# Pre-norm gain: one-row load, spread over the partitions through a K=1 matmul and PSUM, with the start-up order of the engines adapted

A Trainium2 kernel in raw Bass, reviewed for correctness before it was run.

## The reference

~~~python
import math
import jax, jax.numpy as jnp
from jax import lax
import numpy as np
D_MODEL = 1024
BATCH = 1
SEQ = 512
DEPTH = 1
DEC_BATCH = 1
DEC_SEQ = 512
PAST_LEN = 128
GRID_W = 64
QBLK = 128
D_PLE = 256
EPS = 1e-6
H_A = 4
DH_A = 64
W_A = H_A * 2 * DH_A
H_B = 8
KV_B = 2
REP_B = H_B // KV_B
DH_B = 64
W_B = H_B * DH_B
ROPE_THETA = 10000.0
H_C = 8
DH_C = 64
W_C = H_C * DH_C
NA_ROWS = 8
NA_COLS = 16
T5_BUCKETS = 32
T5_MAX_DIST = 128
IN_SIZES = (
    2 * H_A * DH_A, 2 * H_A * DH_A, W_A, W_A,
    W_B, KV_B * DH_B, KV_B * DH_B, W_B,
    W_C, W_C, W_C, W_C,
    3 * D_MODEL,
)
IN_W = sum(IN_SIZES)
kernel_name = "hybrid_diff_gqa_natten_encoder"
def rms_norm(x, g):
    x32 = x.astype(jnp.float32)
    y = x32 * lax.rsqrt(jnp.mean(x32 * x32, axis=-1, keepdims=True) + EPS)
    return (y * g.astype(jnp.float32)).astype(x.dtype)
def to_blocks(t):
    b, s = t.shape[:2]
    return jnp.moveaxis(t.reshape(b, s // QBLK, QBLK, *t.shape[2:]), 1, 0)
def from_blocks(t):
    nb, b, q = t.shape[:3]
    return jnp.moveaxis(t, 0, 1).reshape(b, nb * q, *t.shape[3:])
def t5_bucket(rel):
    nb = T5_BUCKETS // 2
    ret = jnp.where(rel > 0, nb, 0)
    n = jnp.abs(rel)
    max_exact = nb // 2
    nf = jnp.maximum(n, 1).astype(jnp.float32)
    large = max_exact + (jnp.log(nf / max_exact) / math.log(T5_MAX_DIST / max_exact)
                         * (nb - max_exact)).astype(jnp.int32)
    large = jnp.minimum(large, nb - 1)
    return ret + jnp.where(n < max_exact, n, large)
def axial_rope_tables(s):
    t = jnp.arange(s)
    row = (t // GRID_W).astype(jnp.float32)
    col = (t % GRID_W).astype(jnp.float32)
    n_freq = DH_B // 4
    inv = ROPE_THETA ** (-jnp.arange(n_freq, dtype=jnp.float32) / n_freq)
    ang = jnp.stack([row[:, None] * inv, col[:, None] * inv], axis=1)
    ang = jnp.stack([ang, ang], axis=2)
    return jnp.cos(ang), jnp.sin(ang)
def apply_axial_rope(x, cos, sin):
    shp = x.shape
    xr = x.reshape(*shp[:-1], 2, 2, DH_B // 4)
    rot = jnp.stack([-xr[..., 1, :], xr[..., 0, :]], axis=-2)
    c = cos[None, :, None].astype(x.dtype)
    s = sin[None, :, None].astype(x.dtype)
    return (xr * c + rot * s).reshape(shp)
def diff_attention(q, k, v, lam, lambda_init, subln_g, rel_bias):
    b, s = q.shape[:2]
    scale = DH_A ** -0.5
    kpos = jnp.arange(s)
    def block(args):
        qb, bi = args
        qpos = bi * QBLK + jnp.arange(QBLK)
        bias = rel_bias[kpos[None, :] - qpos[:, None] + s - 1]
        bias = jnp.transpose(bias, (2, 3, 0, 1))
        logits = jnp.einsum('bqhmd,bkhmd->bhmqk', qb, k).astype(jnp.float32) * scale + bias
        p = jax.nn.softmax(logits, axis=-1)
        attn = (p[:, :, 0] - lam * p[:, :, 1]).astype(v.dtype)
        return jnp.einsum('bhqk,bkhe->bqhe', attn, v)
    o = from_blocks(lax.map(block, (to_blocks(q), jnp.arange(s // QBLK))))
    o = rms_norm(o, subln_g) * (1.0 - lambda_init)
    return o.reshape(b, s, W_A)
def gqa_attention(q, k, v):
    b, s = q.shape[:2]
    scale = DH_B ** -0.5
    def block(qb):
        logits = jnp.einsum('bqgrd,bkgd->bgrqk', qb, k).astype(jnp.float32) * scale
        p = jax.nn.softmax(logits, axis=-1).astype(v.dtype)
        return jnp.einsum('bgrqk,bkgd->bqgrd', p, v)
    o = from_blocks(lax.map(block, to_blocks(q)))
    return o.reshape(b, s, W_B)
def neighbourhood_attention(q, k, v, rpb):
    b, s = q.shape[:2]
    rows = s // GRID_W
    wr = min(NA_ROWS, rows)
    band = min(wr + QBLK // GRID_W - 1, rows)
    scale = DH_C ** -0.5
    kg = k.reshape(b, rows, GRID_W, H_C, DH_C)
    vg = v.reshape(b, rows, GRID_W, H_C, DH_C)
    kc = jnp.tile(jnp.arange(GRID_W), band)
    kr_off = jnp.repeat(jnp.arange(band), GRID_W)
    def block(args):
        qb, bi = args
        t = bi * QBLK + jnp.arange(QBLK)
        qr = t // GRID_W
        qc = t % GRID_W
        sr = jnp.clip(qr - wr // 2, 0, rows - wr)
        sc = jnp.clip(qc - NA_COLS // 2, 0, GRID_W - NA_COLS)
        b0 = jnp.clip(sr[0], 0, rows - band)
        kb = lax.dynamic_slice_in_dim(kg, b0, band, axis=1).reshape(b, band * GRID_W, H_C, DH_C)
        vb = lax.dynamic_slice_in_dim(vg, b0, band, axis=1).reshape(b, band * GRID_W, H_C, DH_C)
        kr = b0 + kr_off
        mask = ((kr[None] >= sr[:, None]) & (kr[None] < (sr + wr)[:, None])
                & (kc[None] >= sc[:, None]) & (kc[None] < (sc + NA_COLS)[:, None]))
        ri = jnp.clip(kr[None] - qr[:, None] + NA_ROWS - 1, 0, 2 * NA_ROWS - 2)
        ci = jnp.clip(kc[None] - qc[:, None] + NA_COLS - 1, 0, 2 * NA_COLS - 2)
        bias = rpb[:, ri, ci].astype(jnp.float32)
        logits = jnp.einsum('bqhd,bkhd->bhqk', qb, kb).astype(jnp.float32) * scale + bias
        logits = jnp.where(mask, logits, -jnp.inf)
        p = jax.nn.softmax(logits, axis=-1).astype(vb.dtype)
        return jnp.einsum('bhqk,bkhd->bqhd', p, vb)
    o = from_blocks(lax.map(block, (to_blocks(q), jnp.arange(s // QBLK))))
    return o.reshape(b, s, W_C)
def mixer_layer(x, p_i, layer_idx, pre_g, w_in, lam_p, subln_g, qn_g, kn_g, rpb,
                wa, wb, wc, w_out, post_g, w_pe, w_pg, rel_bias, rope_cos, rope_sin):
    b, s, _ = x.shape
    h = rms_norm(x, pre_g)
    u = h @ w_in
    split_points = np.cumsum(IN_SIZES)[:-1].tolist()
    aq, ak, av, ag, bq, bk, bv, bg, cq, ck, cv, cg, mg = jnp.split(u, split_points, axis=-1)
    lambda_init = 0.8 - 0.6 * math.exp(-0.3 * layer_idx)
    lp = lam_p.astype(jnp.float32)
    lam = jnp.exp(jnp.sum(lp[0] * lp[1])) - jnp.exp(jnp.sum(lp[2] * lp[3])) + lambda_init
    ya = diff_attention(aq.reshape(b, s, H_A, 2, DH_A), ak.reshape(b, s, H_A, 2, DH_A),
                        av.reshape(b, s, H_A, 2 * DH_A), lam, lambda_init, subln_g, rel_bias)
    ya = ya * jax.nn.silu(ag)
    qh = apply_axial_rope(rms_norm(bq.reshape(b, s, H_B, DH_B), qn_g), rope_cos, rope_sin)
    kh = apply_axial_rope(rms_norm(bk.reshape(b, s, KV_B, DH_B), kn_g), rope_cos, rope_sin)
    yb = gqa_attention(qh.reshape(b, s, KV_B, REP_B, DH_B), kh, bv.reshape(b, s, KV_B, DH_B))
    yb = yb * jax.nn.silu(bg)
    yc = neighbourhood_attention(cq.reshape(b, s, H_C, DH_C), ck.reshape(b, s, H_C, DH_C),
                                 cv.reshape(b, s, H_C, DH_C), rpb)
    yc = yc * jax.nn.silu(cg)
    gates = jax.nn.sigmoid(mg).reshape(b, s, 3, D_MODEL)
    m = gates[:, :, 0] * (ya @ wa) + gates[:, :, 1] * (yb @ wb) + gates[:, :, 2] * (yc @ wc)
    x = x + rms_norm(m @ w_out, post_g)
    x = x + jax.nn.sigmoid(x @ w_pg) * (p_i @ w_pe)
    return x
def trunk(x, p, t5_table, pre_norm_g, w_in, lambda_qk, subln_g, q_norm_g, k_norm_g, na_rpb,
          w_branch_a, w_branch_b, w_branch_c, w_out, post_norm_g, w_ple_proj, w_ple_gate):
    s = x.shape[1]
    rel = jnp.arange(-(s - 1), s)
    rel_bias = t5_table[t5_bucket(rel)].astype(jnp.float32).reshape(2 * s - 1, H_A, 2)
    rope_cos, rope_sin = axial_rope_tables(s)
    for i in range(DEPTH):
        x = mixer_layer(x, p[i], i, pre_norm_g[i], w_in[i], lambda_qk[i], subln_g[i],
                        q_norm_g[i], k_norm_g[i], na_rpb[i], w_branch_a[i], w_branch_b[i],
                        w_branch_c[i], w_out[i], post_norm_g[i], w_ple_proj[i], w_ple_gate[i],
                        rel_bias, rope_cos, rope_sin)
    return x
def setup_inputs(seed: int = 0) -> dict:
    key = jax.random.key(seed)
    ks = jax.random.split(key, 20)
    f32 = jnp.float32
    def nrm(k, shape, scale):
        return jax.random.normal(k, shape, f32) * scale
    return {
        "x_prompt": nrm(ks[0], (BATCH, SEQ, D_MODEL), 1.0),
        "x_sample": nrm(ks[1], (DEC_BATCH, DEC_SEQ, D_MODEL), 1.0),
        "p_prompt": nrm(ks[2], (DEPTH, BATCH, SEQ, D_PLE), 1.0),
        "p_sample": nrm(ks[3], (DEPTH, DEC_BATCH, DEC_SEQ, D_PLE), 1.0),
        "t5_table": nrm(ks[4], (T5_BUCKETS, 2 * H_A), 0.2),
        "pre_norm_g": 1.0 + nrm(ks[5], (DEPTH, D_MODEL), 0.1),
        "w_in": nrm(ks[6], (DEPTH, D_MODEL, IN_W), D_MODEL ** -0.5),
        "lambda_qk": nrm(ks[7], (DEPTH, 4, DH_A), 0.1),
        "subln_g": 1.0 + nrm(ks[8], (DEPTH, 2 * DH_A), 0.1),
        "q_norm_g": 1.0 + nrm(ks[9], (DEPTH, DH_B), 0.1),
        "k_norm_g": 1.0 + nrm(ks[10], (DEPTH, DH_B), 0.1),
        "na_rpb": nrm(ks[11], (DEPTH, H_C, 2 * NA_ROWS - 1, 2 * NA_COLS - 1), 0.2),
        "w_branch_a": nrm(ks[12], (DEPTH, W_A, D_MODEL), W_A ** -0.5),
        "w_branch_b": nrm(ks[13], (DEPTH, W_B, D_MODEL), W_B ** -0.5),
        "w_branch_c": nrm(ks[14], (DEPTH, W_C, D_MODEL), W_C ** -0.5),
        "w_out": nrm(ks[15], (DEPTH, D_MODEL, D_MODEL), D_MODEL ** -0.5),
        "post_norm_g": 1.0 + nrm(ks[16], (DEPTH, D_MODEL), 0.1),
        "w_ple_proj": nrm(ks[17], (DEPTH, D_PLE, D_MODEL), D_PLE ** -0.5),
        "w_ple_gate": nrm(ks[18], (DEPTH, D_MODEL, D_MODEL), D_MODEL ** -0.5),
    }
def reference(x_prompt, x_sample, p_prompt, p_sample, t5_table, pre_norm_g, w_in, lambda_qk,
              subln_g, q_norm_g, k_norm_g, na_rpb, w_branch_a, w_branch_b, w_branch_c, w_out,
              post_norm_g, w_ple_proj, w_ple_gate):
    y_prompt = trunk(x_prompt, p_prompt, t5_table, pre_norm_g, w_in, lambda_qk, subln_g,
                     q_norm_g, k_norm_g, na_rpb, w_branch_a, w_branch_b, w_branch_c, w_out,
                     post_norm_g, w_ple_proj, w_ple_gate)
    y_sample = trunk(x_sample, p_sample, t5_table, pre_norm_g, w_in, lambda_qk, subln_g,
                     q_norm_g, k_norm_g, na_rpb, w_branch_a, w_branch_b, w_branch_c, w_out,
                     post_norm_g, w_ple_proj, w_ple_gate)
    return (y_prompt, y_sample)
_drawn_inputs = setup_inputs
def setup_inputs(seed=0):
    import zlib
    import numpy as np
    out = dict(_drawn_inputs(seed))
    spreads = {}
    factors = {'q_norm_g': 8.0, 'k_norm_g': 8.0, 'na_rpb': 3.795}
    for name, (base, spread) in spreads.items():
        noise = np.random.default_rng([zlib.crc32(name.encode()), seed]).standard_normal(out[name].shape)
        drawn = base * np.exp(spread * noise) if base else spread * noise
        out[name] = __import__('jax').numpy.asarray(drawn.astype(out[name].dtype))
    for name, factor in factors.items():
        out[name] = (out[name] * factor).astype(out[name].dtype)
    return out
~~~

## The kernel before

This version passed the check below.

Parts that the change does not touch are left out, as marked.

~~~python
import concourse.bass as bass
from concourse import mybir
from contextlib import ExitStack
F32 = mybir.dt.float32
F32R = mybir.dt.float32r
ALU = mybir.AluOpType
ACT = mybir.ActivationFunctionType
AX = mybir.AxisListType
P = 128
D = 1024
KC = D // P
TOK = 1024
TILES = TOK // P
GROUPS = 2
SEQ = TOK // GROUPS
QT = SEQ // P
GRID_W = 64
ROWS = SEQ // GRID_W
CB = P // ROWS
HD = 64
UNITS = 4
D_PLE = 256
T5 = 32
REL = 2 * SEQ - 1
ZW = 16 * 6 + 64 * 7 + 16
WIN = (ROWS - 1) * GRID_W + 48
NBIAS = 7 * P
EPS = 1e-6
LAMBDA_INIT = 0.2
SCALE = HD ** -0.5
NEG = -3.0e38
LEAD = 8
TILES_A = UNITS * TILES
TILES_C = UNITS * TILES
BEFORE_C = 2 * UNITS * TILES
HALVES_A = 4 + TILES_A
BEFORE_B = UNITS * TILES
TILES_B = UNITS * TILES
HALF_GROUPS = UNITS * TILES // 2
B_STAGE = [1, 0, 1, 0, 1, 0, 1, 0]
B_SLOT = [1, 0, 1, 0, 0, 1, 1, 0, 1]
B_BLOCK = [0, 1, 3, 2, 5, 4, 6]
B_N = {("q", 1): 0, ("g", 0): 1, ("g", 1): 2, ("q", 2): 3, ("g", 2): 4, ("q", 3): 5, ("g", 3): 6, ("m", 0): 7,
       ("m", 1): 8}
B_HEAD = [("q", 1, 0, 0, KC)]
B_TABLE = {
# ... lines 47 to 79 left out
B_TAIL = [("m", 1, 1, 3, KC)]
def b_ends(pieces):
    return [(name, unit, g) for name, unit, g, _, end in pieces if end == KC]
B_ENDS = {T: [half for part in B_TABLE[T] for half in b_ends(part)] for T in range(TILES_B)}
B_ORDER = b_ends(B_HEAD) + [half for T in range(TILES_B) for half in B_ENDS[T]] + b_ends(B_TAIL)
B_SPLITS = {0: [2], 4: [3], TILES + 3: [4], TILES + 7: [5], 2 * TILES + 3: [6], 2 * TILES + 7: [7],
            3 * TILES + 3: [8]}
ROPE_AT = {1: 1, TILES + 3: 2, TILES + 4: 3, 2 * TILES + 3: 4, 2 * TILES + 4: 5}
BACK_AT = {TILES * i + 5 + 2 * g: 2 * i + g for i in range(UNITS - 1) for g in range(GROUPS)}
EARLY_CHUNKS = 3
C_KEYS = [(0, 2), (0, 3), (1, 4), (2, 4)]
C_BIAS = [0, 2 * P, 2 * P, 5 * P]
C_PARTS = [(1, 2), (0, 3), (0, 2)]
C_FIRST = [0, 2 * P, 5 * P]
C_LAST_USE = [5, 7, 8]
C_END = {2: ([("m0", 0, 0, 3)], [("m0", 0, 3, 5)]),
# ... lines 96 to 101 left out
N_A = 0
N_KQV = 16
N_MERGE = [19, 42, 74]
PAIRS = [range(1, KC // 2), range(1, KC // 2), range(1, KC // 2 - 1)]
HALF_K = 2 * P
N_B = 35
N_C = 58
N_OUT = 90
EARLY = KC - 2
N_PG = [N_OUT + 2, N_OUT + KC + 4]
N_PE = N_OUT + KC + 2
KEPT = 6
EMBEDS = [(t, 0) for t in range(KEPT)] + [(0, 1), (1, 1), (6, 0), (6, 1), (7, 0), (7, 1)] \
    + [(t, 1) for t in range(2, KEPT)]
FIRST_USE = [EMBEDS.index((t, 0)) for t in range(TILES)]
def build_program(nc, w_qkvg_a, w_qg_b, w_qkvg_c, w_gates, w_branch, w_out, w_pg, w_pe,
# ... lines 118 to 120 left out
    with ExitStack() as ctx:
        def sb(name, shape, dt=F32):
            return ctx.enter_context(nc.sbuf_tensor(name, shape, dt))
        def sb_two_views(name, shape):
            with nc.sbuf_tensor(name + "_plain", shape, F32) as plain:
                pass
            return plain, sb(name, shape, F32R)
        def sem(name):
            return ctx.enter_context(nc.semaphore(name))
# ... lines 130 to 140 left out
        v_lo_plain, v_lo = sb_two_views("v_lo", [P, TILES, 3 * HD])
        vg, vg_r = sb_two_views("vg", [P, TOK])
        pt_hi = sb("pt_hi", [P, 2, QT, SEQ], F32R)
        pt_lo = sb("pt_lo", [P, 2, QT, SEQ], F32R)
        s = sb("s", [P, 2, 2, SEQ])
        tables, tables_r = sb_two_views("tables", [P, 2 * NBIAS + ZW])
# ... lines 147 to 152 left out
        ps = ctx.enter_context(nc.psum_tensor("ps", [P, 8, 512], F32))
        bias = tables[:, 0:2 * NBIAS].rearrange("p (e n) -> p e n", e=2)
        bias_a = [bias] + [m[:, 2 * i:2 * i + 2, :, :].rearrange("p t k q -> p (t k q)")[:, 0:2 * NBIAS]
                           .rearrange("p (e n) -> p e n", e=2) for i in range(1, UNITS)]
        raw = tables[:, 2 * NBIAS:]
        rope_tab = tables[:, 0:1280]
        rope_buf = tables[:, 1280:1280 + TOK]
        lambda_in = s[:, 1, 0, 0:4 * HD]
        neg_half = small[:, 0:1]
        lam = small[:, 1:2]
        subg = small[:, 2:3]
        ones2 = small[:, 4:6]
        lam_sum = small[:, 6:8]
        lam_exp = small[:, 8:10]
        x_ss = small[:, 16:24]
        x_rstd = small[:, 24:32]
        a_ss = small[:, 32:64]
        a_rstd = small[:, 64:96]
        head_ss, head_rstd = small[:, 96:112], small[:, 112:128]
        const_in = sem("const_in")
        gain_in = sem("pre_gain_in")
        warm_ready = sem("warm_tile_ready")
        ident_loaded = sem("ident_in")
        t5_in = sem("t5_table_in")
        first_half = sem("first_halves_done")
        x_in = [sem(f"x_in{i}") for i in range(TILES)]
        lam_summed = sem("lambda_summed")
        lam_exped = sem("lambda_exp")
        f_turned = sem("t5_bias_in_psum")
        f_saved = sem("t5_bias_in_sbuf")
        f_stored = sem("t5_bias_in_dram")
        raw_in = sem("raw_bias_in")
        raw_used = sem("raw_bias_spread")
        bias_ready = sem("bias_ready")
        w_in_slot = [sem("stage0_in"), sem("stage1_in")]
        w_hi_done = sem("w_hi_done")
        w_ready = sem("w_split")
        block_done = sem("block_done")
        half_done = sem("half_block_done")
        qa_hi_done = sem("a_q_hi_done")
# ... lines 193 to 204 left out
        x_pow = sem("x_rstd_ready")
        x_scaled = sem("x_scaled")
        x_turned = sem("x_turned")
        h_hi_done = sem("h_hi_done")
# ... lines 209 to 300 left out
        f32 = lambda ap: ap.bitcast(F32)
        banks = lambda b: ps[:, b:b + 2, :].rearrange("p b n -> p (b n)")
        flat = lambda t: t[:, :, :].rearrange("p a n -> p (a n)")
        x_row = lambda t: m[:, t, :, :].rearrange("p k q -> p (k q)")
        y_row = lambda i: y[:, bass.ds(i, 1), :].rearrange("p a n -> p (a n)")
        s_row = lambda slot: s[:, slot, :, :].rearrange("p e n -> p (e n)")
        m_tile = lambda t: m[:, bass.ds(t, 1), :, :].rearrange("p t k q -> p (t k q)")
        flat4 = lambda t: t[:, :, :, :].rearrange("p a b n -> p (a b n)")
        y_hi, y_lo = flat4(pt_hi), flat4(pt_lo)
        lhs = [(q_hi, q_lo), (k_hi, k_lo)]
        pg_parts = [(y_hi, y_lo), (h_hi[:, 0:4, :].rearrange("p a n -> p (a n)"),
                                   h_lo[:, 0:4, :].rearrange("p a n -> p (a n)"))]
        p_hi, p_lo = flat(v_hi), flat(v_lo)
        x2t = [(hi[:, :], lo[:, :]) for hi, lo in lhs] + [(h_hi[:, k, :], h_lo[:, k, :]) for k in range(4, KC)]
        p_raw = y[:, 2:4, :].rearrange("p a n -> p (a n)")
        o_tile = lambda c: y[:, c, 0:512]
        e_tile = lambda c: vg[:, c * 512:(c + 1) * 512]
        out_early = [y[:, k, :] for k in range(UNITS)] + [vg[:, :], rope_buf]
        warm_tile = pt_hi[:, 0, 0, :]
        FIRST = (KC - 2) * P
        X_BANKS = [2, 6, 0]
        FIRST_BANKS = {("q", 0): 4, ("k", 0): 5, ("q", 1): 0, ("k", 1): 1}
        y_squares = x_row(0)[:, 0:SEQ]
        v_plain = x_row(1)[:, 0:SEQ]
        first_k, first_q, first_v = x_row(2), x_row(3), x_row(4)
        first_side = x_row(6)
        RAW_ROW = [2 * NBIAS + ZW, P]
        raw_c = [raw, spare[:, SEQ:2 * SEQ]]
        RAW_ROW_C = [RAW_ROW, [TOK, P]]
        v_plain_c = spare[:, 0:SEQ]
        def state_half(part, k, g):
            chunks = part.rearrange("p (c n) -> p c n", c=UNITS) if len(part.shape) == 2 else part[:, :, :]
            return chunks[:, 2 * k:2 * k + 2, g * SEQ:(g + 1) * SEQ]
        two = lambda ap: ap.rearrange("p (c n) -> p c n", c=2)
        by_four = lambda ap: ap.rearrange("p (t q) -> p t q", t=QT)
        in_place = {1: (state_half(y_hi, 0, 1), state_half(y_lo, 0, 1)),
                    2: (state_half(y_r, 0, 1), state_half(y_r, 1, 1)),
                    4: (state_half(y_r, 0, 0), state_half(y_r, 1, 0))}
        sums_in_place = {2: state_half(y, 1, 1), 4: state_half(y, 1, 0)}
        first_of = lambda part: part[:, :, :].rearrange("p a n -> p (a n)")[:, 0:TOK]
        T_PARTS = [{**in_place, 3: (two(vg_r[:, :]), two(spare_r[:, :]))},
# ... lines 342 to 344 left out
        T_SUMS = [{**sums_in_place, 3: two(spare[:, :])},
                  {**sums_in_place, 3: two(q_lo_plain[:, :])},
                  {2: two(k_lo_plain[:, :]), 3: two(tables[:, 0:TOK]), 4: two(first_of(v_lo_plain))}]
        T_ORDER = [4, 2, 3, 1]
# ... lines 349 to 433 left out
        def _(sp):
# ... lines 435 to 442 left out
            def load_merge_rest(b):
# ... lines 444 to 455 left out
                        sp.sem_inc(w_in_slot[n % 2], 16)
                        load_w(n + 4 * p + 5, (n + 1) % 2, w_gates[b * KC + 2 * p + 3])
                    else:
                        sp.wait_ge(w_ready, LEAD + n + 14)
                        sp.sem_inc(w_in_slot[(n + 1) % 2], 16)
                        sp.wait_ge(w_ready, LEAD + n + 16)
                if KC // 2 - 1 not in PAIRS[b]:
                    for f in range(2):
                        load_w(n + 14 + f, (n + f) % 2, w_branch[b * KC + 6 + f])
            def load_rope(gain, swapped):
                sp.dma_start(rope_tab[:, 0:512], rope_cos).then_inc(rope_in, 16)
                sp.dma_start(rope_tab[:, 512:1024], rope_sin).then_inc(rope_in, 16)
                sp.dma_start(rope_tab[:, 1024:1152], gain.broadcast_to([P, P])).then_inc(rope_in, 16)
                sp.dma_start(rope_tab[:, 1152:1280], swapped.broadcast_to([P, P])).then_inc(rope_in, 16)
            def load_x(t):
                sp.dma_start(x_row(t), x_tok[t]).then_inc(x_in[t], 16)
            for t in range(2):
                load_x(t)
            sp.dma_start(vg[:, :], pre_g.broadcast_to([P, D])).then_inc(gain_in, 16)
            sp.dma_start(ident[:, :], ident_in).then_inc(ident_loaded, 16)
            for t in range(2, 4):
                load_x(t)
            sp.wait_ge(x_in[2], 16)
            sp.dma_start(tables[0:T5, 0:8], t5_table).then_inc(t5_in, 16)
            sp.dma_start(y[0:T5, 1, :], t5_onehot).then_inc(t5_in, 16)
            load_w(N_A, 0, w_qkvg_a[0])
            for t in range(4, 6):
                load_x(t)
            load_w(N_A + 1, 1, w_qkvg_a[1])
            for t in range(6, TILES):
                load_x(t)
            sp.dma_start(subg, subln_g).then_inc(const_in, 16)
            sp.dma_start(lambda_in, lambda_rows.broadcast_to([P, 4 * HD])).then_inc(const_in, 16)
            sp.dma_start(mask[:, :, :], c_mask).then_inc(const_in, 16)
            sp.wait_ge(f_saved, LEAD + 1)
            sp.dma_start(f_scratch, y[0:8, 0, :]).then_inc(f_stored, 16)
            sp.wait_ge(f_stored, 16)
# ... lines 493 to 550 left out
            sp.wait_ge(out_w_split, LEAD + EARLY)
            sp.dma_start(vg[:, :], post_g.broadcast_to([P, D])).then_inc(g_in, 16)
            for c in range(2):
                sp.dma_start(y[:, c, :], x_tok[c]).then_inc(xr_in[c], 16)
# ... lines 555 to 578 left out
        def _(pool):
            steps = Steps(pool_step)
            def inv_sqrt(dst, src, signal):
                n = src.shape[-1]
                nc.gpsimd.tensor_tensor(dst, src, neg_half.broadcast_to([P, n]), ALU.pow).then_inc(signal, 1)
            for signal in (w_summed, raw_used, bias_ready, x_pow, head_pow, y_pow, r_pow, b_pow, b_added, b_roped, w_ready, pool_step):
                pool.sem_inc(signal, LEAD)
# ... lines 586 to 744 left out
            def out_tile(i, c, last):
# ... lines 746 to 750 left out
                pool.wait_ge(r_var, LEAD + 2 * i + c + 1)
                inv_sqrt(x_rstd[:, c:c + 1], x_ss[:, c:c + 1], r_pow)
            with pool.Fori(0, TILES // 2 - 1) as i:
                for c in range(2):
                    out_tile(i, c, False)
            for c in range(2):
                out_tile(TILES // 2 - 1, c, c == 1)
            for k in range(KC):
                cols = slice(k * 512, (k + 1) * 512)
                split_w(N_PG[1] + k, k % 2, dst=pg_parts[1][1][:, cols], width=512, hi=pg_parts[1][0][:, cols])
        @block.tensor
        def _(pe):
            mm = nc.tensor.matmul
            last = UNITS - 1
            def keep_warm(bank, count):
                for _ in range(count):
                    mm(ps[:, bank, :], warm_tile[:, 0:P], warm_tile, start=True, stop=True)
            pe.wait_ge(warm_ready, 1)
            keep_warm(0, 20)
            for signal in (product_done, f_turned, x_turned, first_half, half_done, va_turned, rope_turned, bh_done, b_turned, b_back, scores, p_turned, p0_turned, mixed,
                           ss_done, spread, r_done, x2_turned, pe_done):
                pe.sem_inc(signal, LEAD)
            pe.sem_inc(turned, LEAD + UNITS)
            pe.sem_inc(block_done, LEAD + N_MERGE[0])
            def project_part(slot, bank, k, first, last):
                for part, (w, h) in enumerate([(w_hi, h_hi), (w_hi, h_lo), (w_lo, h_hi)]):
                    for g in range(GROUPS):
                        done = mm(ps[:, bank + g, :], w[:, slot, k * P:(k + 1) * P],
                                  h[:, k, g * SEQ:(g + 1) * SEQ],
                                  start=first and part == 0, stop=last and part == 2)
                return done
            def project(n, slot, bank, chunks=range(KC)):
                if 0 in chunks:
                    pe.wait_ge(w_ready, LEAD + n + 1)
                for k in chunks:
                    done = project_part(slot, bank, k, k == 0, k == KC - 1)
                if KC - 1 in chunks:
                    done.then_inc(block_done, 1)
            def project_half(T, chunks):
                slot, g = 0 if half_of(T)[0] in ("q", "v", "bk", "bv") else 1, half_of(T)[2]
                for k in chunks:
                    for part, (w, h) in enumerate([(w_hi, h_hi), (w_hi, h_lo), (w_lo, h_hi)]):
                        done = mm(ps[:, half_bank(T), :], w[:, slot, k * P:(k + 1) * P],
                                  h[:, k, g * SEQ:(g + 1) * SEQ],
                                  start=k == 0 and part == 0, stop=k == KC - 1 and part == 2)
                return done
            def turn(src, bank, signal):
                for t in range(TILES):
                    done = nc.tensor.transpose(banks(bank)[:, t * P:(t + 1) * P], src[:, t * P:(t + 1) * P],
                                               ident[:, :])
                done.then_inc(signal, 1)
            def score_a(T):
# ... lines 803 to 805 left out
                for part, (q, k) in enumerate([(q_hi, k_hi), (q_hi, k_lo), (q_lo, k_hi)]):
                    for e in range(2):
                        rows = slice(e * HD, (e + 1) * HD)
                        done = mm(ps[:, 2 + 2 * (T % 2) + e, :], q[rows, q_cols], k[rows, k_cols],
                                  start=part == 0, stop=part == 2)
                done.then_inc(scores, 1)
# ... lines 812 to 1165 left out
                    merge_branch(b, 7, n + 15, 1 - slot)
            def first_product(name, g, chunks):
                slot = "qk".index(name)
                bank = FIRST_BANKS[name, g]
                if 0 in chunks:
                    pe.wait_ge(w_ready, LEAD + N_A + slot + 1)
                    pe.wait_ge(h_ready, LEAD + (g + 1) * QT)
                for k in chunks:
                    for part, (w, h) in enumerate([(w_hi, h_hi), (w_hi, h_lo), (w_lo, h_hi)]):
                        done = mm(ps[:, bank, :], w[:, slot, k * P:(k + 1) * P], h[:, k, g * SEQ:(g + 1) * SEQ],
                                  start=k == 0 and part == 0, stop=k == KC - 1 and part == 2)
                if KC - 1 in chunks:
                    done.then_inc(first_half if g == 0 else half_done, 1)
            def turn_x(t):
                pe.wait_ge(x_scaled, LEAD + t + 1)
                if t >= 3:
                    pe.wait_ge(h_ready, LEAD + t - 2)
                turn(x_row(t), X_BANKS[t % 3], x_turned)
            pe.wait_ge(ident_loaded, 16)
            turn_x(0)
            turn_x(1)
            keep_warm(0, 6)
            turn_x(2)
            pe.wait_ge(t5_in, 32)
            for c in range(2):
                done = mm(ps[0:8, 4 + c, :], tables[0:T5, 0:8], y[0:T5, 1, c * 512:(c + 1) * 512],
                          start=True, stop=True)
            done.then_inc(f_turned, 1)
            turn_x(3)
            pe.wait_ge(h_ready, LEAD + 2)
            keep_warm(X_BANKS[1], 6)
            pe.wait_ge(f_saved, LEAD + 1)
            first_product("q", 0, range(2))
            turn_x(4)
            first_product("q", 0, range(2, KC))
            turn_x(5)
            first_product("k", 0, range(2))
            turn_x(6)
            first_product("k", 0, range(2, 5))
            turn_x(7)
            first_product("k", 0, range(5, KC))
            first_product("q", 1, range(KC))
            first_product("k", 1, range(KC))
# ... lines 1209 to 1331 left out
        def _(act):
# ... lines 1333 to 1341 left out
            def split_w(n, slot, uses, dst=None, width=TOK, free=False, staged=None):
                staged = slot if staged is None else staged
                act.wait_ge(w_in_slot[staged], 16 * uses)
                if dst is None:
                    if not free:
                        act.wait_ge(block_done, LEAD + n - 1)
                    dst = w_hi[:, slot, 0:width]
                nc.scalar.copy(dst, stage[:, staged, 0:width]).then_inc(w_hi_done, 1)
            def to_hi(dst, bank, scale, signal):
                nc.scalar.activation(dst, banks(bank), ACT.Copy, scale=scale).then_inc(signal, 1)
            def q_to_hi(u, bank):
                act.wait_ge(scores, LEAD + 8 * u)
# ... lines 1354 to 1364 left out
            def square_heads(n_turned, bank, dst):
                act.wait_ge(turned, LEAD + n_turned)
                nc.scalar.activation(dst, banks(bank), ACT.Square).then_inc(squared, 1)
            def exp_a(T):
                act.wait_ge(maxed, LEAD + T + 1)
# ... lines 1370 to 1378 left out
            def probs_hi_a(T):
                act.wait_ge(p_turned, LEAD + T + 1)
                if T % QT == 0:
                    act.wait_ge(mixed, LEAD + T // QT - 1)
                nc.scalar.copy(*turned_a(pt_hi, T)).then_inc(pt_hi_done, 1)
            def square_a(c):
                act.wait_ge(mixed, LEAD + c + 1)
# ... lines 1386 to 1394 left out
            def half_out(T):
# ... lines 1396 to 1404 left out
                elif name == "v":
                    act.wait_ge(va_turned, LEAD + c)
                    nc.scalar.copy(v_plain, src).then_inc(va_plain, 1)
                elif name == "g":
                    act.wait_ge(y_ready, LEAD + max(c - 1, 0))
                    nc.scalar.activation(vg[:, cols], src, ACT.Tanh, scale=0.5).then_inc(ga_tanh, 1)
                else:
                    dst = {"bk": first_k, "bq": first_q, "bv": first_v}[name]
                    nc.scalar.copy(dst[:, cols], src).then_inc(first_plain, 1)
            def split_a(n):
                i, k = divmod(n, 4)
# ... lines 1416 to 1447 left out
            def probs_hi_c(T, e):
                act.wait_ge(*[(p0_turned, LEAD + BEFORE_C - TILES_C + T + 1), (p_turned, LEAD + BEFORE_C + T + 1)][e])
                if T >= QT:
                    act.wait_ge(mixed, LEAD + 2 * UNITS + HALF_GROUPS + T // 2 - 1)
                nc.scalar.copy(*turned_c(pt_hi, T, e)).then_inc(pt0_hi_done if e == 0 else pt_hi_done, 1)
            def values_hi_c(T):
                _, unit, g = half_of_c(T)
# ... lines 1455 to 1466 left out
            def half_out_c(T):
# ... lines 1468 to 1478 left out
                elif name == "v":
                    act.wait_ge(va_turned, a + c)
                    nc.scalar.copy(v_plain_c, src).then_inc(va_plain, 1)
                else:
                    act.wait_ge(y_ready, LEAD + 2 * UNITS + HALF_GROUPS + 2 * max(c - 1, 0))
                    nc.scalar.activation(vg[:, cols], src, ACT.Tanh, scale=0.5).then_inc(ga_tanh, 1)
            def m0_out(g):
                act.wait_ge(half_done, LEAD + HALVES_A + 5 + TILES_C - 6 + g)
# ... lines 1487 to 1517 left out
            def split_y(b, c):
# ... lines 1519 to 1522 left out
                act.wait_ge(mixed, LEAD + 2 * UNITS + b * HALF_GROUPS)
                nc.scalar.copy(y_hi[:, c * TOK:(c + 1) * TOK], y[:, c, :]).then_inc(y_hi_done, 1)
            def merge_tanh(b, f, n, c):
                act.wait_ge(block_done, LEAD + n + 1)
                act.wait_ge(merged, LEAD + b * KC + f - 1)
                nc.scalar.activation(s_row(c), banks(gate_bank(b, c)), ACT.Tanh, scale=0.5).then_inc(mg_tanh, 1)
            def merge(b):
                n, slot = N_MERGE[b], N_MERGE[b] % 2
                uses = lambda k: (n + k) // 2 + 1
                def pair(p):
# ... lines 1533 to 1539 left out
                    act.wait_ge(w_summed, LEAD + 2 * number + 1)
                    nc.scalar.copy(w_hi[:, slot, 2 * HALF_K:3 * HALF_K], raw_w[:, 3 * HALF_K:]).then_inc(s1_hi_done, 1)
                    if p > 1:
                        merge_tanh(b, 2 * p, n + 4 * p - 1, 0)
# ... lines 1544 to 1550 left out
                    if p == 1:
                        act.wait_ge(t_ready, LEAD + 4 * b + 4)
                    nc.scalar.copy(partial[b][0], by_four(ps[:, 0, :])).then_inc(p1_saved, 1)
                    if last:
                        merge_tanh(b, 7, n + 13, 1)
# ... lines 1556 to 1563 left out
                for k in T_ORDER[:3]:
                    if b == 2 and k == 3:
                        act.wait_ge(merged, LEAD + b * KC + 1)
                    nc.scalar.copy(T_PARTS[b][k][0], T_SUMS[b][k]).then_inc(t_hi_done, 1)
                split_w(n + 5, 1 - slot, uses(5))
                merge_tanh(b, 2, n + 3, 0)
                for p in PAIRS[b]:
                    pair(p)
                if KC // 2 - 1 not in PAIRS[b]:
                    merge_tanh(b, 6, n + 11, 0)
                    split_w(n + 14, slot, uses(14), width=512)
                    split_w(n + 15, 1 - slot, uses(15), width=512)
                    merge_tanh(b, 7, n + 13, 1)
            def square_x(t):
                act.wait_ge(x_in[t], 16)
                act.wait_ge(x_sq, LEAD + t - 1)
                nc.scalar.activation(y[:, 2 + t % 2, :], x_row(t), ACT.Square, scale=D ** -0.5,
                                     accum_out=x_ss[:, t:t + 1]).then_inc(x_sq, 1)
            def h_hi_part(t):
                act.wait_ge(x_turned, LEAD + t + 1)
                nc.scalar.copy(h_hi[:, :, t * P:(t + 1) * P],
                               banks(X_BANKS[t % 3]).rearrange("p (k q) -> p k q", k=KC)).then_inc(h_hi_done, 1)
            def first_hi(name, g):
                act.wait_ge(first_half if g == 0 else half_done, LEAD + 1 + "qk".index(name))
                dst, signal = (q_hi, qa_hi_done) if name == "q" else (k_hi, ka_hi_done)
                nc.scalar.activation(dst[:, g * SEQ:(g + 1) * SEQ], ps[:, FIRST_BANKS[name, g], :], ACT.Copy,
                                     scale=SCALE if name == "q" else 1.0).then_inc(signal, 1)
            for t in range(4):
                square_x(t)
            h_hi_part(0)
            h_hi_part(1)
            split_w(0, 0, 1)
            h_hi_part(2)
            square_x(4)
            h_hi_part(3)
            act.wait_ge(f_turned, LEAD + 1)
            nc.scalar.copy(y[0:8, 0, :], ps[0:8, 4:6, :].rearrange("p b n -> p (b n)")).then_inc(f_saved, 1)
            square_x(5)
            split_w(N_A + 1, 1, 1)
            square_x(6)
            h_hi_part(4)
            square_x(7)
            for t in range(5, TILES):
                h_hi_part(t)
                if t == 6:
                    first_hi("q", 0)
# ... lines 1610 to 1651 left out
            def probs_hi_b(T, e):
                act.wait_ge(*[(p0_turned, LEAD + T + 1), (p_turned, LEAD + BEFORE_B + T + 1)][e])
                if T >= QT:
                    act.wait_ge(mixed, LEAD + 2 * UNITS + T // 2 - 1)
                nc.scalar.copy(*turned_b(pt_hi, T, e)).then_inc(pt0_hi_done if e == 0 else pt_hi_done, 1)
            def half_out_b(name, unit, g):
                src = ps[:, bank_b(name, unit, g), :]
                cols = slice(g * SEQ, (g + 1) * SEQ)
                act.wait_ge(bh_done, LEAD + B_ORDER.index((name, unit, g)) + 1)
                if name == "q":
                    r = 2 * (unit - 1) + g
                    act.wait_ge(b_back, LEAD + max(r - 1, 0))
                    nc.scalar.copy(rope_buf[:, cols], src).then_inc(b_plain, 1)
                elif name == "g":
                    act.wait_ge(y_ready, LEAD + 2 * UNITS + 2 * max(2 * unit + g - 1, 0))
                    nc.scalar.activation(vg[:, cols], src, ACT.Tanh, scale=0.5).then_inc(gb_tanh, 1)
            def square_half(r):
                bank, _, side, _ = rope_half(r)
# ... lines 1670 to 1717 left out
            split_w(N_MERGE[1] + 2, 0, N_MERGE[1] // 2 + 2, width=512, free=True)
            nc.scalar.activation(s_row(0), banks(gate_bank(1, 0)), ACT.Tanh, scale=0.5).then_inc(mg_tanh, 1)
            save_minor(1, HALF_GROUPS - 1)
            for c in range(UNITS):
# ... lines 1722 to 1732 left out
            for g in range(GROUPS):
                nc.scalar.copy(k_hi[:, g * SEQ:(g + 1) * SEQ], ps[:, 2 + g, :]).then_inc(ka_hi_done, 1)
            split_c(N_C + 3)
            half_out_c(-2)
# ... lines 1737 to 1751 left out
            def out_w_hi(chunks):
                for k in chunks:
                    act.wait_ge(out_w_in[k], 16)
                    nc.scalar.copy(h_hi[:, k, :], out_early[k]).then_inc(out_w_hi_done, 1)
            out_w_hi(range(4))
            act.wait_ge(merged, LEAD + 3 * KC - 2)
# ... lines 1758 to 1814 left out
        def _(dve):
            steps = Steps(dve_step)
            sub = lambda out, whole, hi: nc.vector.tensor_tensor(out, whole, f32(hi), ALU.subtract)
            stt = nc.vector.scalar_tensor_tensor
            nc.vector.memset(f32(warm_tile), 1.0).then_inc(warm_ready, 1)
            for signal in (q_ready, k_ready, v_ready):
                dve.sem_inc(signal, LEAD + UNITS)
# ... lines 1822 to 1843 left out
            def k_to_lo(k_count, bank):
                dve.wait_ge(k_hi_done, LEAD + k_count + 1)
                sub(k_lo[:, :], banks(bank), k_hi[:, :]).then_inc(k_ready, 1)
            def max_a(T):
                i, t = divmod(T, TILES)
# ... lines 1849 to 1872 left out
            def probs_lo_a(T):
                dve.wait_ge(pt_hi_done, LEAD + T + 1)
                dst, src = turned_a(pt_lo, T)
                sub(dst, src, turned_a(pt_hi, T)[0]).then_inc(pt_ready, 1)
            def values_lo_a(T):
                _, unit, g = half_of(T)
# ... lines 1879 to 1882 left out
            def half_lo(T):
# ... lines 1884 to 1891 left out
                elif name == "k":
                    dve.wait_ge(ka_hi_done, LEAD + c + 1)
                    sub(k_lo[:, cols], src, k_hi[:, cols]).then_inc(ka_ready, 1)
                elif name == "g":
                    dve.wait_ge(ga_tanh, LEAD + c + 1)
# ... lines 1897 to 1911 left out
            def norm_y(c):
                i, g = divmod(c, GROUPS)
                part = y[:, i, g * SEQ:(g + 1) * SEQ]
                dve.wait_ge(spread, LEAD + c + 1)
                stt(out=part, in0=ps[:, 1, :], scalar=subg, in1=part, op0=ALU.mult, op1=ALU.mult).then_inc(y_normed, 1)
            def step_a(T):
                i, t = divmod(T, TILES)
# ... lines 1919 to 1935 left out
            def split_y(b, c):
                dve.wait_ge(y_hi_done, LEAD + b * UNITS + c + 1)
                sub(y_lo[:, c * TOK:(c + 1) * TOK], y[:, c, :], y_hi[:, c * TOK:(c + 1) * TOK]).then_inc(y_split, 1)
            def merge_add(b, f, n, c):
                gate_row = s_row(c)
# ... lines 1941 to 2013 left out
                merge_add(b, 0, n + 2, 0)
                if between:
                    between()
                for j in range(3):
                    state_lo(j)
                merge_add(b, 1, n + 4, 1)
                state_lo(3)
                for p in PAIRS[b]:
                    pair(p, before_6 if p == KC // 2 - 1 else None)
                if KC // 2 - 1 not in PAIRS[b]:
                    if before_6:
                        before_6()
                    merge_add(b, 6, n + 14, 0)
                    if before_7:
                        before_7()
                    merge_add(b, 7, n + 15, 1)
            def h_scale(t):
                dve.wait_ge(x_pow, LEAD + t + 1)
                stt(out=x_row(t), in0=x_row(t), scalar=x_rstd[:, t:t + 1], in1=vg[:, :], op0=ALU.mult,
                    op1=ALU.mult).then_inc(x_scaled, 1)
            def h_lo_part(t):
                dve.wait_ge(h_hi_done, LEAD + t + 1)
                sub(h_lo[:, :, t * P:(t + 1) * P], banks(X_BANKS[t % 3]).rearrange("p (k q) -> p k q", k=KC),
                    h_hi[:, :, t * P:(t + 1) * P]).then_inc(h_ready, 1)
            def first_lo(name, g):
                src, cols = ps[:, FIRST_BANKS[name, g], :], slice(g * SEQ, (g + 1) * SEQ)
                if name == "q":
                    dve.wait_ge(qa_hi_done, LEAD + g + 1)
                    stt(out=q_lo[:, cols], in0=src, scalar=SCALE, in1=f32(q_hi[:, cols]), op0=ALU.mult,
                        op1=ALU.subtract).then_inc(qa_ready, 1)
                else:
                    dve.wait_ge(ka_hi_done, LEAD + g + 1)
                    sub(k_lo[:, cols], src, k_hi[:, cols]).then_inc(ka_ready, 1)
            dve.wait_ge(gain_in, 16)
            for t in range(3):
                h_scale(t)
            h_lo_part(0)
            h_scale(3)
            for t in range(1, 4):
                h_lo_part(t)
            for t in range(4, 6):
                h_scale(t)
            h_lo_part(4)
            for t in range(6, TILES):
                h_scale(t)
            for t in range(5, TILES):
                h_lo_part(t)
            first_lo("q", 0)
            dve.wait_ge(const_in, 16 * 3)
            steps.done(dve, nc.vector.memset(ones2, 1.0))
            rows = lambda_in.rearrange("p (a b d) -> p a b d", a=2, b=2)
            prod = s[:, 0, 0, 0:2 * HD].rearrange("p (a d) -> p a d", a=2)
            steps.done(dve, nc.vector.tensor_tensor(prod, rows[:, :, 0, :], rows[:, :, 1, :], ALU.mult))
            nc.vector.tensor_reduce(lam_sum, prod, AX.X, ALU.add).then_inc(lam_summed, 1)
            steps.done(dve, nc.vector.tensor_scalar(subg, subg, 1.0 - LAMBDA_INIT, None, ALU.mult))
# ... lines 2069 to 2109 left out
            def probs_lo_c(T, e):
                dve.wait_ge(*[(pt0_hi_done, LEAD + BEFORE_C - TILES_C + T + 1), (pt_hi_done, LEAD + BEFORE_C + T + 1)][e])
                dst, src = turned_c(pt_lo, T, e)
                sub(dst, src, turned_c(pt_hi, T, e)[0]).then_inc(pt0_ready if e == 0 else pt_ready, 1)
            def values_lo_c(T):
                _, unit, g = half_of_c(T)
# ... lines 2116 to 2120 left out
            def half_lo_c(T):
# ... lines 2122 to 2129 left out
                elif name == "k":
                    dve.wait_ge(ka_hi_done, LEAD + c + 1)
                    sub(k_lo[:, cols], src, k_hi[:, cols]).then_inc(ka_ready, 1)
                elif name == "g":
                    dve.wait_ge(ga_tanh, LEAD + c + 1)
                    stt(out=vg[:, cols], in0=vg[:, cols], scalar=1.0, in1=src, op0=ALU.add, op1=ALU.mult) \
                        .then_inc(ga_ready, 1)
            def take_y(phase, h):
# ... lines 2138 to 2144 left out
                dve.wait_ge(*[(gb_ready, LEAD + c + 1), (ga_ready, LEAD + 2 * UNITS + c + 1)][phase - 1])
                stt(out=part, in0=part, scalar=0.5, in1=vg[:, cols], op0=ALU.mult, op1=ALU.mult).then_inc(y_ready, 1)
            def step_c(T):
                i, t = divmod(T, TILES)
# ... lines 2149 to 2223 left out
            def probs_lo_b(T, e):
                dve.wait_ge(*[(pt0_hi_done, LEAD + T + 1), (pt_hi_done, LEAD + BEFORE_B + T + 1)][e])
                dst, src = turned_b(pt_lo, T, e)
                sub(dst, src, turned_b(pt_hi, T, e)[0]).then_inc(pt0_ready if e == 0 else pt_ready, 1)
            def half_lo_b(name, unit, g):
                if name == "g":
# ... lines 2230 to 2290 left out
            for g in range(GROUPS):
                dve.wait_ge(ka_hi_done, LEAD + 2 * UNITS + g + 1)
                sub(k_lo[:, g * SEQ:(g + 1) * SEQ], ps[:, 2 + g, :], k_hi[:, g * SEQ:(g + 1) * SEQ]).then_inc(ka_ready, 1)
            max_c(0)
            max_c(1)
# ... lines 2296 to 2306 left out
            def out_w_lo(chunks):
                for k in chunks:
                    dve.wait_ge(out_w_hi_done, LEAD + k + 1)
                    sub(h_lo[:, k, :], out_early[k], h_hi[:, k, :]).then_inc(out_w_split, 1)
            def first_lo():
                out_w_lo(range(4))
# ... lines 2313 to 2338 left out
            def turned_lo(t):
                slot = t % KEPT
                dve.wait_ge(x2_hi_done, LEAD + t + 1)
                sub(x2t[slot][1], banks(4 + 2 * (t % 2)), x2t[slot][0]).then_inc(x2_split, 1)
                dve.wait_ge(p_hi_done, LEAD + t + 1)
                cols = slice(slot * 256, (slot + 1) * 256)
                sub(p_lo[:, cols], p_raw[:, t * 256:(t + 1) * 256], p_hi[:, cols]).then_inc(p_split, 1)
            def embed(e):
                t, half = EMBEDS[e]
# ... lines 2348 to 2374 left out
def kernel(**inputs):
# ... lines 2376 to 2404 left out
    def rope_rows(a):
        a = np.broadcast_to(a, (SEQ, 2, 2, n_freq)).reshape(ROWS, QT, CB, HD).transpose(0, 2, 1, 3)
        return np.ascontiguousarray(np.tile(a.reshape(P, QT, 1, HD), (1, 1, 2, 1)).reshape(P, -1))
    cos = rope_rows(np.cos(ang)[:, :, None, :])
    sin = rope_rows(np.sin(ang)[:, :, None, :] * sign)
    gains = lambda g: np.ascontiguousarray(np.tile(g.reshape(1, HD), (1, 2)))
# ... lines 2411 to 2443 left out
    args = {name: nc.dram_tensor(f"in_{name}", a.shape, mybir.dt.from_np(a.dtype), kind="ExternalInput").ap()
            for name, a in data.items()}
    args["f_scratch"] = nc.dram_tensor("f_scratch", (8, TOK), F32, kind="Internal").ap()
    args["out"] = nc.dram_tensor("out", (TILES, P, D), F32, kind="ExternalOutput").ap()
# ... lines 2448 to 2452 left out
~~~

## The change

The kernel used to broadcast the pre-norm gain to 128 partitions with a DMA in the middle of the first x loads. Now only one 4 KiB row is loaded. VectorE splits it into fp32r high and low parts, and TensorE multiplies both by a row of ones so that the gain appears on all partitions in PSUM banks 4 and 5. ScalarE saves it into `vg` for later tiles, while the first two `h_scale` calls take the gain straight from PSUM. Fewer warm-up matmuls run at the start, because the spread itself keeps TensorE busy.

~~~diff
--- before.py
+++ after.py
@@ -170,8 +170,11 @@
         a_rstd = small[:, 64:96]
         head_ss, head_rstd = small[:, 96:112], small[:, 112:128]
         const_in = sem("const_in")
         gain_in = sem("pre_gain_in")
+        gain_split = sem("pre_gain_split")
+        gain_spread = sem("pre_gain_in_psum")
+        gain_saved = sem("pre_gain_saved")
         warm_ready = sem("warm_tile_ready")
         ident_loaded = sem("ident_in")
         t5_in = sem("t5_table_in")
         first_half = sem("first_halves_done")
@@ -316,8 +319,9 @@
         o_tile = lambda c: y[:, c, 0:512]
         e_tile = lambda c: vg[:, c * 512:(c + 1) * 512]
         out_early = [y[:, k, :] for k in range(UNITS)] + [vg[:, :], rope_buf]
         warm_tile = pt_hi[:, 0, 0, :]
+        gain_parts = [part[0:1, 1, 0:2, :].rearrange("p k n -> p (k n)") for part in (pt_hi, pt_lo)]
         FIRST = (KC - 2) * P
         X_BANKS = [2, 6, 0]
         FIRST_BANKS = {("q", 0): 4, ("k", 0): 5, ("q", 1): 0, ("k", 1): 1}
         y_squares = x_row(0)[:, 0:SEQ]
@@ -470,9 +474,9 @@
             def load_x(t):
                 sp.dma_start(x_row(t), x_tok[t]).then_inc(x_in[t], 16)
             for t in range(2):
                 load_x(t)
-            sp.dma_start(vg[:, :], pre_g.broadcast_to([P, D])).then_inc(gain_in, 16)
+            sp.dma_start(vg[0:1, :], pre_g).then_inc(gain_in, 16)
             sp.dma_start(ident[:, :], ident_in).then_inc(ident_loaded, 16)
             for t in range(2, 4):
                 load_x(t)
             sp.wait_ge(x_in[2], 16)
@@ -765,9 +769,9 @@
             def keep_warm(bank, count):
                 for _ in range(count):
                     mm(ps[:, bank, :], warm_tile[:, 0:P], warm_tile, start=True, stop=True)
             pe.wait_ge(warm_ready, 1)
-            keep_warm(0, 20)
+            keep_warm(0, 10)
             for signal in (product_done, f_turned, x_turned, first_half, half_done, va_turned, rope_turned, bh_done, b_turned, b_back, scores, p_turned, p0_turned, mixed,
                            ss_done, spread, r_done, x2_turned, pe_done):
                 pe.sem_inc(signal, LEAD)
             pe.sem_inc(turned, LEAD + UNITS)
@@ -1180,14 +1184,23 @@
                 pe.wait_ge(x_scaled, LEAD + t + 1)
                 if t >= 3:
                     pe.wait_ge(h_ready, LEAD + t - 2)
                 turn(x_row(t), X_BANKS[t % 3], x_turned)
+            pe.wait_ge(gain_split, 2)
+            for c in range(2):
+                for part in range(2):
+                    done = mm(ps[:, 4 + c, :], warm_tile[0:1, 0:P], gain_parts[part][:, c * 512:(c + 1) * 512],
+                              start=part == 0, stop=part == 1)
+            done.then_inc(gain_spread, 1)
+            keep_warm(0, 4)
             pe.wait_ge(ident_loaded, 16)
             turn_x(0)
             turn_x(1)
             keep_warm(0, 6)
             turn_x(2)
             pe.wait_ge(t5_in, 32)
+            pe.wait_ge(gain_saved, 1)
+            pe.wait_ge(x_scaled, LEAD + 2)
             for c in range(2):
                 done = mm(ps[0:8, 4 + c, :], tables[0:T5, 0:8], y[0:T5, 1, c * 512:(c + 1) * 512],
                           start=True, stop=True)
             done.then_inc(f_turned, 1)
@@ -1587,9 +1600,13 @@
                 act.wait_ge(first_half if g == 0 else half_done, LEAD + 1 + "qk".index(name))
                 dst, signal = (q_hi, qa_hi_done) if name == "q" else (k_hi, ka_hi_done)
                 nc.scalar.activation(dst[:, g * SEQ:(g + 1) * SEQ], ps[:, FIRST_BANKS[name, g], :], ACT.Copy,
                                      scale=SCALE if name == "q" else 1.0).then_inc(signal, 1)
-            for t in range(4):
+            for t in range(2):
+                square_x(t)
+            act.wait_ge(gain_spread, 1)
+            nc.scalar.copy(vg[:, :], banks(4)).then_inc(gain_saved, 1)
+            for t in range(2, 4):
                 square_x(t)
             h_hi_part(0)
             h_hi_part(1)
             split_w(0, 0, 1)
@@ -2028,9 +2045,10 @@
                         before_7()
                     merge_add(b, 7, n + 15, 1)
             def h_scale(t):
                 dve.wait_ge(x_pow, LEAD + t + 1)
-                stt(out=x_row(t), in0=x_row(t), scalar=x_rstd[:, t:t + 1], in1=vg[:, :], op0=ALU.mult,
+                gain = banks(4) if t < 2 else vg[:, :]
+                stt(out=x_row(t), in0=x_row(t), scalar=x_rstd[:, t:t + 1], in1=gain, op0=ALU.mult,
                     op1=ALU.mult).then_inc(x_scaled, 1)
             def h_lo_part(t):
                 dve.wait_ge(h_hi_done, LEAD + t + 1)
                 sub(h_lo[:, :, t * P:(t + 1) * P], banks(X_BANKS[t % 3]).rearrange("p (k q) -> p k q", k=KC),
@@ -2044,10 +2062,16 @@
                 else:
                     dve.wait_ge(ka_hi_done, LEAD + g + 1)
                     sub(k_lo[:, cols], src, k_hi[:, cols]).then_inc(ka_ready, 1)
             dve.wait_ge(gain_in, 16)
-            for t in range(3):
+            nc.vector.tensor_copy(gain_parts[0], vg[0:1, :]).then_inc(gain_split, 1)
+            dve.wait_ge(gain_split, 1)
+            sub(gain_parts[1], vg[0:1, :], gain_parts[0]).then_inc(gain_split, 1)
+            dve.wait_ge(gain_spread, 1)
+            for t in range(2):
                 h_scale(t)
+            dve.wait_ge(gain_saved, 1)
+            h_scale(2)
             h_lo_part(0)
             h_scale(3)
             for t in range(1, 4):
                 h_lo_part(t)
~~~

## The check

The check is the build for the chip, then a run in the instruction-level simulator with its race detector on. The run must end, and the outputs must be finite and agree with the reference within bounds. The ways it can end:

A. it passes
B. a data race: two accesses to the same memory (SBUF, PSUM or DRAM) that nothing orders, a PSUM bank conflict among them
C. a semaphore race: a wait that different increments can meet, or an increment or clear that is not ordered with a wait and can change what the wait sees
D. deadlock or hang: instructions wait on each other for ever, whether the build finds the cycle, the simulator stops, or the run times out
E. NaN or inf turns up in an output or on the way
F. wrong values: finite, but they differ from the reference by more than the check allows
G. a read of memory that was never written or still holds another tile's data, or an access out of bounds
H. the build refuses the kernel: no space, an operand or instruction that the hardware rules do not allow, or a check of the builder such as low-precision accumulation
I. the chip stops the program with an error

## The review, before the run

**PSUM banks 4 and 5 (highest risk).**
- Writer: TensorE, four matmuls, with `gain_spread` on the last.
- First reader: ScalarE, `act.wait_ge(gain_spread, 1)` then `nc.scalar.copy(vg[:, :], banks(4))`.
- Second reader: VectorE, `dve.wait_ge(gain_spread, 1)` then `h_scale(0)` and `h_scale(1)` with `gain = banks(4) if t < 2`.
- VectorE waits on `gain_saved` only before `h_scale(2)`. Its other wait, `x_pow`, needs only `square_x(0)` and `square_x(1)`, which precede the copy on ScalarE.
- Nothing therefore orders the copy against the first two scalings. Both engines read all 128 partitions of the same two banks.

The overlap is also likely in time. The gain row must pass a DMA, two VectorE instructions and four matmuls, so `gain_spread` is probably the last event that either engine waits for. Each then reads 1024 columns, about 1 µs.

The Trainium skill, "PSUM — Partial Sum Buffer", counts ScalarE and VectorE in one bank and quadrant at once as a collision even when both only read. In the code shown, ScalarE and VectorE readers of one bank are ordered by data: `h_lo_part` after `h_hi_done`, `first_lo` after `qa_hi_done`, `k_to_lo` after `k_hi_done`. This is the one visible pair without an order. An ordinary data-race test ignores two reads; a bank-conflict test need not.

**Reuse of banks 4 and 5.** The T5 matmul waits for `gain_saved` and `x_scaled` at `LEAD + 2`, so both readers are finished. `first_product("q", 0, ...)` still waits for `f_saved`. Safe.

**`gain_parts`.** They lie at `[0:1, 1, 0:2, :]` of `pt_hi` and `pt_lo`; each is 2×512 = 1024 contiguous elements. `warm_tile` is `pt_hi[:, 0, 0, :]`, so they are disjoint. The subtraction reads the high part after `dve.wait_ge(gain_split, 1)`; TensorE waits for 2. Later probability writes follow TensorE's progress, and both writers have waited on `gain_spread`. Safe.

**`vg`.** The DMA writes row 0 before `gain_in` reaches 16. VectorE reads it twice before `gain_split` reaches 2. ScalarE overwrites the whole tensor only after `gain_spread`. `h_scale(2)` waits for `gain_saved`. No unwritten row is read. Safe.

**Counts.** `gain_in` gets 16, `gain_split` 1+1, `gain_spread` 1 and `gain_saved` 1. Each has one producer, and none has a LEAD in the code shown or in its waits.

**Deadlock.** TensorE's wait needs only the DMA and VectorE. ScalarE's copy needs only TensorE, and comes before `square_x(2)`. `turn_x(2)` needs `h_scale(2)`, hence `gain_saved`, which does not need the T5 matmul. No cycle.

**Operands.** The stationary operand is [1,128], the moving one [1,512], and the output is one full bank. K=1 is new among the visible matmuls, but both operands start at partition 0. `scalar_tensor_tensor` has one PSUM tensor input. `pre_g` was broadcast to [P, D]; a (1, D) row matches `vg[0:1, :]`.

**Numerics.** Each bank accumulates high plus low times one, opened by `start=part == 0`. The warm tile holds 1.0, and `warm_ready` was awaited. The residual error is far below the bounds.

**Warm-up.** `keep_warm(0, 4)` writes bank 0 before `turn_x(2)` needs it, in TensorE order. Safe.

Three extra semaphores could exceed the supply only if it was nearly spent.

Least trust: the unordered ScalarE copy and VectorE scalings on banks 4 and 5. The remaining doubt is whether the check counts two reads as a conflict.

Chances: A 38%, B 52%, C 1%, D 2%, E 0.5%, F 2%, G 1%, H 3%, I 0.5%.

Forecast: B.

## The result

The version failed with a data race.

~~~text
PsumBankConflict: PSUM bank conflict (core 0): DVE READ(ps) and the earlier Activation READ(ps) both use PSUM bank 4, partitions 0-31, and nothing orders them: the earlier instruction is Activation instruction #3 and engine DVE is only synchronized with Activation instructions through #1. Two engines may not access one 2048-byte PSUM bank within the same 32-partition quadrant at the same time, reads included and whether or not their bytes overlap (here partitions 0-127 on Activation and 0-127 on DVE): the bank is one single-ported RAM per partition and the hardware does not arbitrate. On trn2 the NEFF runs to completion and NRT reports TRAINIUM_NC_ERROR_TYPE_PSUM_COLLISION (NRT_EXEC_COMPLETED_WITH_ERR, code 1004), a colliding read can return corrupted data and a colliding Activation or DVE write is mostly dropped; measured for every pairing of a PE write, an Activation read or write and a DVE read or write in one block, clean across quadrants and across banks. Order the two with a semaphore wait, or put them on different banks. (neuron-cc's scheduler fences such pairs, in a pass concourse does not run; Tile serializes the accesses to each PSUM bank.)
Prior Instruction I-8580 : ACT TensorCopy wait:S[pre_gain_in_psum]>=1 out=[dt.float32@vg_plain_set:[[1024, 128], [1, 1024]]] in=[dt.float32@ps_set+2048:[[4096, 128], [1, 1024]]]  update:S[pre_gain_saved]++1
Current Instruction I-10739 : DVE TensorScalarPtr wait:S[x_rstd_ready]>=9 out=[dt.float32@m_set:[[8192, 128], [1, 1024]]] in=[dt.float32@m_set:[[8192, 128], [1, 1024]], dt.float32@small_set+24:[[128, 128], [1, 1]], dt.float32@ps_set+2048:[[4096, 128], [1, 1024]]] op0=AluOpType.mult reverse0=False op1=AluOpType.mult reverse1=False apply_transpose=False is_tensor_scalar_addr=False is_scalar_tensor_tensor=True is_tensor_tensor_scan=False negate_second_output=False  update:S[x_scaled]++1
~~~

## The repair

A later version passed the same check. Against the failing version:

~~~diff
--- before.py
+++ after.py
@@ -1597,19 +1597,19 @@
                 nc.scalar.copy(h_hi[:, :, t * P:(t + 1) * P],
                                banks(X_BANKS[t % 3]).rearrange("p (k q) -> p k q", k=KC)).then_inc(h_hi_done, 1)
             def first_hi(name, g):
                 act.wait_ge(first_half if g == 0 else half_done, LEAD + 1 + "qk".index(name))
                 dst, signal = (q_hi, qa_hi_done) if name == "q" else (k_hi, ka_hi_done)
                 nc.scalar.activation(dst[:, g * SEQ:(g + 1) * SEQ], ps[:, FIRST_BANKS[name, g], :], ACT.Copy,
                                      scale=SCALE if name == "q" else 1.0).then_inc(signal, 1)
             for t in range(2):
                 square_x(t)
-            act.wait_ge(gain_spread, 1)
+            act.wait_ge(x_scaled, LEAD + 2)
             nc.scalar.copy(vg[:, :], banks(4)).then_inc(gain_saved, 1)
             for t in range(2, 4):
                 square_x(t)
             h_hi_part(0)
             h_hi_part(1)
             split_w(0, 0, 1)
             h_hi_part(2)
             square_x(4)
             h_hi_part(3)
~~~

## Why

The fault is a pair of reads of PSUM banks 4 and 5, one on ScalarE and one on VectorE, with no order between them.

**The two readers.** `banks(4)` is `ps[:, 4:6, :]`, so it covers banks 4 and 5 on all 128 partitions. After the spread matmuls, ScalarE runs:

- `act.wait_ge(gain_spread, 1)`
- `nc.scalar.copy(vg[:, :], banks(4)).then_inc(gain_saved, 1)`

VectorE runs `dve.wait_ge(gain_spread, 1)`, then `h_scale(0)` and `h_scale(1)`. For these, `gain = banks(4) if t < 2 else vg[:, :]` selects PSUM. `dve.wait_ge(gain_saved, 1)` comes only after both, in front of `h_scale(2)`.

**Why nothing orders them.** Both engines wait for the same TensorE event. That orders each of them after the matmuls, but not against each other. The only other wait in `h_scale(0)` is `x_pow` at `LEAD + 1`. With `LEAD = 8` this is the `wait:S[x_rstd_ready]>=9` in the message. The scalar operand `small_set+24` is the first column of `x_rstd`, so the reported instruction is `h_scale(0)`.

The message calls the copy Activation instruction #3 and says VectorE is synchronized only through #1. That fits `square_x(0)`, `square_x(1)` and the copy as #1 to #3, with `x_pow` carrying the order of the first square. The count is a reading of the message, since part of ScalarE's start-up code is left out.

In the other direction, ScalarE did not wait for any `h_scale` before the copy. "Earlier" in the message is therefore only the simulator's sequence. The message states its rule as two engines on one bank and quadrant at the same time, "reads included", and reports the pair because "nothing orders them".

`h_scale(1)` had the same gap. Its `x_pow` wait at `LEAD + 2` can reach no further than `square_x(1)`, which is still ahead of the copy on ScalarE. The run stopped at the first pair, so a second report is not shown.

**The repair.** One line changes. ScalarE's wait becomes `act.wait_ge(x_scaled, LEAD + 2)`. `x_scaled` is incremented by each `h_scale`, and the existing `turn_x` waits use the same base of `LEAD`, so `LEAD + 2` means that both PSUM scalings have completed. The copy then starts after the last VectorE read of the two banks.

The removed wait is not lost. VectorE passes `dve.wait_ge(gain_spread, 1)` before `h_scale(0)`, so `x_scaled` at `LEAD + 2` already implies that the matmuls are done.

No cycle arises. `square_x(0)` and `square_x(1)` stand before the copy on ScalarE and supply the two scalings. `h_scale(2)`, which needs the copy, stands after them on VectorE.

This is a cure: the two accesses are now ordered on any machine, and the later version passed. Its cost is that the copy, and `square_x(2)` behind it, wait for two VectorE scalings.

**What has no part in it.** The high and low split of the gain, the warm-up counts and the T5 waits are unchanged by the repair. With it, TensorE's `pe.wait_ge(x_scaled, LEAD + 2)` before the T5 matmul is already implied by its `gain_saved` wait.

Making VectorE wait for `gain_saved` before `h_scale(0)` should also order the pair (not run).

**Not settled.** How far the two reads overlapped in time is not shown. The speed of either version is not shown either.

## On a chip

It can do harm on a chip. The Trainium skill, "PSUM — Partial Sum Buffer", reports that a ScalarE read and a VectorE read of one bank and quadrant at once raise a collision error (status 1004) and mostly return wrong data, which here could corrupt the gain in `vg` or the first two scaled tiles. Whether the two reads really overlap on a chip in this kernel is not shown.

## The review in hindsight

The review was right, and its first section names the reported pair. The deciding step was to list every reader of banks 4 and 5 and then ask what orders the readers with each other: "VectorE waits on `gain_saved` only before `h_scale(2)`." It then closed the one other path by noting that `x_pow` depends only on squares that precede the copy on ScalarE.

The paragraph on likely overlap in time was not needed. The message rests on the absence of an order, not on how long the reads run.

The 38% for a pass came from doubt whether two reads count. The hardware page that the review itself relied on lists read against read among the collisions.

## What to carry to other kernels

When a change gives a PSUM bank a second reader on another engine, list the readers and find the wait that orders them with each other. Two engines that wait for the same producer are ordered after it, but that wait does not order them against one another. On trn2 a ScalarE read and a VectorE read of one bank and 32-partition quadrant at the same time conflict even though neither writes. Let one reader wait for the semaphore that the other raises on completion, and check that this wait still implies the producer's.
